# A change to a kernel

A Trainium2 kernel in raw Bass for eight cores. Each change is traced through the code before it is run; then its result is given, and at the end why.

## The inputs

From the reference program:

~~~python
D_MODEL = 2048
BATCH = 1
SEQ = 512
DEPTH = 1
CHUNK = 64
Q_BLOCK = 128
MIX_WIDTH = D_MODEL
RWKV_HEAD_DIM = 64
RWKV_WIDTH = MIX_WIDTH // 2
RWKV_HEADS = RWKV_WIDTH // RWKV_HEAD_DIM
DECAY_LORA = 96
ICLR_LORA = 96
GATE_LORA = 256
GN_EPS = 64e-5
QK_NOPE_DIM = 128
QK_ROPE_DIM = 64
V_HEAD_DIM = 128
MLA_WIDTH = MIX_WIDTH - RWKV_WIDTH
MLA_HEADS = MLA_WIDTH // V_HEAD_DIM
Q_LORA_RANK = 512
KV_LORA_RANK = 256
ROPE_THETA = 10000.0
D_FF = 5632
CONV_WIDTH = 3
NORM_EPS = 1e-6
N_MOD = 6
RWKV_COLS = 3 * RWKV_WIDTH + DECAY_LORA + ICLR_LORA + GATE_LORA
MLA_COLS = Q_LORA_RANK + KV_LORA_RANK + QK_ROPE_DIM
IN_COLS = RWKV_COLS + MLA_COLS
kernel_name = "hybrid_rwkv7_mla_convffn_block"
~~~

The reference program's inputs, by name, type and shape, before any split over the cores:

~~~text
x: float32 [1, 512, 2048]
c: float32 [1, 2048]
positions: int32 [1, 512]
w_mod: float32 [1, 2048, 12288]
b_mod: float32 [1, 12288]
g_pre_mix: float32 [1, 2048]
w_in: float32 [1, 2048, 4352]
mu_shift: float32 [1, 3520]
w0: float32 [1, 1024]
w_decay_up: float32 [1, 96, 1024]
a0: float32 [1, 1024]
w_iclr_up: float32 [1, 96, 1024]
w_gate_up: float32 [1, 256, 1024]
k_k: float32 [1, 1024]
k_a: float32 [1, 1024]
r_k: float32 [1, 16, 64]
ln_x_g: float32 [1, 1024]
ln_x_b: float32 [1, 1024]
q_norm_g: float32 [1, 512]
w_q_up: float32 [1, 512, 1536]
kv_norm_g: float32 [1, 256]
w_kv_up: float32 [1, 256, 2048]
w_out: float32 [1, 2048, 2048]
g_post_mix: float32 [1, 2048]
g_pre_ffn: float32 [1, 2048]
w_ffn_up: float32 [1, 2048, 11264]
conv_w: float32 [1, 3, 11264]
conv_b: float32 [1, 11264]
w_ffn_down: float32 [1, 5632, 2048]
g_post_ffn: float32 [1, 2048]
~~~

## The kernel

This version passes the check below. Parts that the changes do not touch are left out, as marked.

~~~python
import math
from contextlib import ExitStack
import concourse.bass as bass
from concourse import mybir
import numpy as np
F32 = mybir.dt.float32
F32R = mybir.dt.float32r
I32 = mybir.dt.int32
ALU = mybir.AluOpType
ACT = mybir.ActivationFunctionType
AX_X = mybir.AxisListType.X
P = 128
D = 2048
T = 512
KD = D // P
CH = 64
NCH = T // CH
# ... lines 18 to 30 left out
HALO = 2
NT_OWN = CH + HALO
# ... lines 33 to 41 left out
FGROUPS = FF // T
UPU = KD // 2
DNU = T // P
# ... lines 45 to 80 left out
    con = np.zeros((P, NCON), np.float32)
    def put(name, a):
        con[:, CON[name]:CON[name] + a.shape[1]] = a
# ... lines 84 to 119 left out
        at = (nc.sbuf_base + 63) // 64 * 64
        self.h = at
        self.z = self.h + 2 * KD * T * 4
        self.con = self.z + KD * T * 4
# ... lines 124 to 128 left out
    def put(self, name, shape, dtype, offset):
        size = 4
        for n in shape[1:]:
            size *= n
        assert offset + size <= self.end, (name, offset + size - self.end)
        if dtype == F32 and offset >= self.work:
            if self.whole is None:
                self.whole = self.nc.alloc_sbuf_tensor_at("work", [P, (self.end - self.work) // 4], F32,
                                                          offset=self.work)
            start = (offset - self.work) // 4
            view = self.whole[:, start:start + size // 4]
            if len(shape) == 3:
                view = view.rearrange("p (a n) -> p a n", n=shape[2])
            if len(shape) == 4:
                view = view.rearrange("p (a b n) -> p a b n", b=shape[2], n=shape[3])
            return view, (offset + size + 63) // 64 * 64
        return self.nc.alloc_sbuf_tensor_at(name, shape, dtype, offset=offset), (offset + size + 63) // 64 * 64
def build_program(nc, d, out):
    with ExitStack() as ctx:
        mem = Mem(nc)
# ... lines 149 to 158 left out
        m["vec"], at = mem.put("vec", [P, NVEC], F32, at)
        m["mod"], at = mem.put("mod", [P, NMOD], F32, at)
        m["gs"], at = mem.put("gs", [P, 2 * KD], F32, at)
        m["omm"], at = mem.put("omm", [P, 28], F32, at)
# ... lines 163 to 167 left out
        m["persist"] = (mem.end - 3 * NPAIR * NT_OWN * 4) // 64 * 64
        at = m["persist"]
        for name in ("y_rwkv", "rwkv_gate", "rwkv_bonus"):
            m[name], at = mem.put(name, [P, NPAIR, NT_OWN], F32, at)
# ... lines 172 to 178 stand in the diff
def con(m, name, n=None):
    at = CON[name]
    return m["con"][:, at:at + (n or P)]
def vec(m, name, i=0):
    return m["vec"][:, bass.ds(i + VEC[name], 1)]
# ... lines 184 to 187 left out
def over(ap, n):
    w = ap.shape[1]
    return ap.rearrange("p (a w) -> p a w", a=1).broadcast_to([ap.shape[0], n, w])
# ... lines 191 to 199 left out
def rotary_angles(dve, m, s, pos, ang, turns, rest):
# ... lines 201 to 226 left out
    step(dve.tensor_tensor(ang[:], ang[:], rest[:], ALU.add))
# ... lines 228 to 234 left out
SHARE = {"start": 10, "first": 8, "second": 3, "solve": 4, "solved": 5, "chain": 3, "end": 1}
STAGE_PRODUCTS = 4 * UNIT_PRODUCTS
assert sum((SHARE["start"], 5 * SHARE["first"], 5 * SHARE["second"], SHARE["solve"], SHARE["solved"],
            (NCH - 1) * SHARE["chain"], SHARE["end"])) == STAGE_PRODUCTS
# ... lines 239 to 242 left out
def stage_mix(nc, mem, m, d):
    NL = len(LEVELS)
    names = ("con", "c_loaded", "vecs", "valid", "kept", "set", "sig", "silu", "squared", "summed", "root", "rstd",
             "pos", "ang", "sin_in", "sin_out", "consts", "z_scaled", "gs", "made", "masked", "hi", "h_lo",
             "mod_summed", "hi_ready", "lo_ready", "unit_used",
             "own", "scaled", "lat", "gd_turned", "latg", "lat_ready", "latg_ready", "kv",
# ... lines 249 to 255 stand in the diff
            s[f"x_loaded{j}"] = nc.alloc_semaphore(f"mx_x_loaded{j}")
        for j in range(MSLOTS):
# ... lines 258 to 261 left out
        def chunks(ap):
            return ap.rearrange("p (c t) -> p c t", t=CH)
        z, bank = m["z"], m["bank"]
        Kc, Bc, Ac, X, XT, tq = (chunks(z[:, n, :]) for n in range(6))
        low = [z[:, 6 + n, :].rearrange("p (a n) -> p a n", a=4) for n in range(2)]
        sw, L, a, t1, kk, k, t2, v_odd = (z[:, 8 + n, :] for n in range(8))
        y_out, gate, bonus = m["y_rwkv"], m["rwkv_gate"], m["rwkv_bonus"]
        Kt, at = mem.put("mx_Kt", [P, NCH, CH], F32, mem.work)
        Bt, at = mem.put("mx_Bt", [P, NCH, CH], F32, at)
        Vt, at = mem.put("mx_Vt", [P, NCH, CH], F32, at)
        AW, at = mem.put("mx_AW", [P, NCH, P], F32, at)
        MT, at = mem.put("mx_MT", [P, NCH, CH], F32, at)
        AkT, at = mem.put("mx_AkT", [P, NCH, CH], F32, at)
        TU, at = mem.put("mx_TU", [P, NCH, P], F32, at)
        GT, at = mem.put("mx_GT", [P, NCH, CH], F32, at)
# ... lines 277 to 289 stand in the diff
        own, at = mem.put("mx_own", [P, OWN_COLS], F32, at)
        silu, at = mem.put("mx_silu", [P, D], F32, at)
        buf, at = mem.put("mx_mods", [P, MSLOTS, D], F32, at)
        assert at <= m["persist"], at - m["persist"]
        v = (v_even[:], v_odd)
        pos, at = mem.put("mx_pos", [P, T], I32, mem.work)
        ang, at = mem.put("mx_ang", [P, T], F32, at)
        turns, at = mem.put("mx_turns", [P, T], F32, at)
        rest, at = mem.put("mx_rest", [P, T], F32, at)
        tables, at = mem.put("mx_tables", [P, 2, T], F32, at)
        tmp, at = mem.put("mx_h", [P, 4, T], F32, at)
        sq, at = mem.put("mx_sq", [P, 2, T], F32, at)
        rstd, at = mem.put("mx_rstd", [P, T], F32, at)
        valid, at = mem.put("mx_valid", [P, T], F32, at)
        row_c = tmp.rearrange("p a n -> p (a n)")
        HALF = (slice(0, CH), slice(CH, P))
# ... lines 306 to 315 stand in the diff
            c = VEC[name] - VEC["w0"] + p
            return m["half"][:, c:c + 1]
        def omm(c):
# ... lines 319 to 324 stand in the diff
            return d["pieces"][u] if u < PIECES else d["w_in"][u - PIECES]
        def unit_width(u):
            return PIECE if u < PIECES else UNIT
        @blk.sync
        def _(sp):
# ... lines 330 to 347 left out
            sp.dma_start(row_c, d["c_row"].broadcast_to([P, D])).then_inc(s["c_loaded"], 16)
            sp.dma_start(m["vec"][:], d["vec"]).then_inc(s["vecs"], 16)
# ... lines 350 to 377 left out
            for p in range(NPAIR):
                mods = list(range(2 * KD + p * PAIR_MODS + MSLOTS, min(2 * KD + (p + 1) * PAIR_MODS + MSLOTS, MODS)))
                units = [stage_unit(p + 3, j) for j in range(4)]
                after = (2, 4, 5)
                if p == NPAIR - 1:
                    units = list(range(stage_unit(LAST_STAGE, 4), UNITS_IN))
                    after = (1, 3, 3)
# ... lines 385 to 410 left out
        def _(act):
            def round_unit(u):
# ... lines 413 to 416 left out
                act.activation(m["w_hi"][:, u % 2, 0:w], m["w_raw"][:, u % 2, 0:w], ACT.Copy).then_inc(s["hi_ready"], 1)
# ... lines 418 to 424 left out
            def rounded(n):
                act.wait_ge(s["masked"], n + 1)
                act.activation(m["h_hi"][:, n, :], tmp[:, n % 4, :], ACT.Copy).then_inc(s["hi"], 1)
            def squared_keys(q):
                act.wait_ge(s["kv"], 2 * q + 1)
# ... lines 430 to 436 stand in the diff
            def norm_root(q):
                act.wait_ge(s["ss"], q + 1)
# ... lines 439 to 444 left out
            def exponents(q):
                act.wait_ge(s["scan_x"], q + 1)
                if q:
                    act.wait_ge(s["rt"], q)
                act.activation(e_in[:], L[:, LAST], ACT.Exp, scale=-DECAY_C).then_inc(s["e_in"], 1)
                act.activation(dCs[:, q % 2, :], chunks(L)[:, :, CH - 1], ACT.Exp, scale=-DECAY_C).then_inc(s["e_in"], 1)
                act.activation(t1, t1, ACT.Exp, scale=-DECAY_C).then_inc(s["e_ex"], 1)
                act.wait_ge(s["e_in"], 2 * q + 2)
# ... lines 453 to 464 left out
            act.activation(m["unit"][:], con(m, "ident"), ACT.Copy).then_inc(s["consts"], 1)
            act.activation(chunks(m["eyes"][:]), over(con(m, "eye", CH), NCH), ACT.Copy).then_inc(s["consts"], 1)
# ... lines 467 to 484 left out
            for n in range(4):
                act.activation(own[:, n * OCOLS:(n + 1) * OCOLS], bank[3 + n][:, 0:OCOLS], ACT.Copy).then_inc(s["own"], 1)
# ... lines 487 to 490 left out
            act.wait_ge(s["latg"], 2)
            act.activation(latg[:], latg[:], ACT.Sigmoid).then_inc(s["latg_ready"], 1)
# ... lines 493 to 500 left out
            def pair(p):
                q = p + 1
                ahead = q < NPAIR
                def level(l):
                    if l < NL - 1:
                        act.wait_ge(s["xp"], p * (NL - 1) + l + 1)
                        act.activation(X, chunks(b_x[:]), ACT.Copy).then_inc(s["xe"], 1)
                    act.wait_ge(s["xtp"], p * NL + l + 1)
                    act.activation(XT, chunks(b_xt[:]), ACT.Copy).then_inc(s["xte"], 1)
                def turned(n, dst):
                    act.wait_ge(s["tr"], p * 5 + n + 1)
                    act.activation(dst, chunks(b_y[:]), ACT.Copy).then_inc(s["tre"], 1)
                if ahead:
                    squared_keys(q)
                    decay_tanh(q)
                    gate_kept(q)
                level(0)
                turned(0, Vt[:])
# ... lines 519 to 522 left out
                turned(1, AW[:, :, 0:CH])
                round_unit(stage_unit(p + 2, 2))
                level(2)
                turned(2, Kt[:])
# ... lines 527 to 529 left out
                turned(3, Bt[:])
# ... lines 531 to 533 left out
                turned(4, AW[:, :, CH:P])
                level(4)
                if not ahead:
                    round_unit(stage_unit(LAST_STAGE, 5))
                act.wait_ge(s["tu"], 2 * p + 1)
                act.activation(TU[:, 0:4, :], four(b_t[:]), ACT.Copy).then_inc(s["tu_a"], 1)
# ... lines 540 to 546 stand in the diff
                        round_unit(stage_unit(p + 3, 0))
# ... lines 548 to 554 stand in the diff
            for p in range(NPAIR):
                pair(p)
        @blk.vector
        def _(dve):
            scaled = [0]
            def shifted(dst, src, c, name):
                n = dst.shape[1]
                scaled[0] += 1
                dve.tensor_scalar(dst, src, omm(c), None, ALU.mult).then_inc(s["scaled"], 1)
# ... lines 564 to 569 stand in the diff
                dve.tensor_tensor_reduce(buf[:, u % MSLOTS, :], buf[:, u % MSLOTS, :], silu[:], 1.0,
                                         vec(m, "b_mod", c), ALU.mult, ALU.add,
                                         accum_out=m["mod"][:, c:c + 1]).then_inc(s["mod_summed"], 1)
# ... lines 573 to 579 left out
            def keys(f):
# ... lines 581 to 583 left out
                if f < KV_STAGES:
                    shifted(k, b_k[:], 8 + f, "kv")
                else:
                    dve.tensor_copy(z[:, (12, 14)[f - KV_STAGES], :], b_k[:]).then_inc(s["lat_kept"], 1)
            def values(f):
                dve.wait_ge(s["unit_used"], stage_unit(f, 3) + 1 if f else PIECES)
                if f < KV_STAGES:
                    if f >= 2:
                        dve.wait_ge(s["tr"], 5 * (f - 2) + 1)
                        dve.wait_ge(s["bonus"], f - 1)
                    shifted(v[f % 2], b_v[:], 16 + f, "kv")
                else:
# ... lines 596 to 602 stand in the diff
                dve.wait_ge(s["norm_root"], q + 1)
                dve.reciprocal(norms[:], norms[:]).then_inc(s["norm"], 1)
            def decay_sums(q):
                dve.wait_ge(s["sw_in"], q + 1)
                dve.tensor_scalar(sw, sw, 0.5, 0.5, ALU.mult, ALU.add).then_inc(s["sw"], 1)
                dve.wait_ge(s["sw"], q + 1)
                dve.tensor_tensor_scan(L, con(m, "reset", T), sw, 0.0, ALU.mult, ALU.add).then_inc(s["L"], 1)
                dve.wait_ge(s["L"], q + 1)
                dve.tensor_tensor(t1, L, sw, ALU.subtract).then_inc(s["scan_x"], 1)
            def normed_keys(q):
                dve.wait_ge(s["spread"], q + 1)
                dve.scalar_tensor_tensor(out=kk, in0=k, scalar=vec(m, "k_k", q), in1=b_wide[:], op0=ALU.mult,
                                         op1=ALU.mult).then_inc(s["kk"], 1)
            def kept_keys(q):
                dve.wait_ge(s["a_in"], q + 1)
                dve.tensor_scalar(t2, a, -1.0, half_bias("k_a", q), ALU.add, ALU.mult).then_inc(s["t2"], 1)
                dve.wait_ge(s["t2"], q + 1)
                dve.wait_ge(s["kk"], q + 1)
                dve.scalar_tensor_tensor(out=k, in0=t2, scalar=1.0, in1=k, op0=ALU.add, op1=ALU.mult).then_inc(s["k2"], 1)
# ... lines 622 to 628 stand in the diff
            def a_tile(q):
                dve.wait_ge(s["e_ex"], q + 1)
                if q:
                    dve.wait_ge(s["tr"], 5 * (q - 1) + 2)
                dve.scalar_tensor_tensor(out=Ac, in0=chunks(kk), scalar=-1.0, in1=chunks(t1), op0=ALU.mult,
                                         op1=ALU.mult).then_inc(s["ac"], 1)
            def k_tile(q):
                dve.wait_ge(s["e_inv"], q + 1)
                if q:
                    dve.wait_ge(s["tr"], 5 * (q - 1) + 3)
                dve.tensor_tensor(Kc, chunks(k), chunks(L), ALU.mult).then_inc(s["kc"], 1)
            def b_tile(q):
                dve.wait_ge(s["b"], q + 1)
                if q:
                    dve.wait_ge(s["tr"], 5 * (q - 1) + 4)
# ... lines 644 to 650 stand in the diff
            dve.memset(m["eps"][:, 0:1], EPS)
            dve.memset(m["eps"][:, 1:2], GN_EPS)
# ... lines 653 to 658 left out
            dve.tensor_scalar(m["omm"][:], m["vec"][:, VEC["mu"]:VEC["mu"] + 28], -1.0, 1.0, ALU.mult, ALU.add)
            dve.tensor_scalar(m["half"][:], m["vec"][:, VEC["w0"]:VEC["w0"] + 4 * NPAIR], 0.5, None,
# ... lines 661 to 663 left out
            for n in range(KD):
# ... lines 665 to 667 left out
                dve.scalar_tensor_tensor(out=m["gs"][:, n:n + 1], in0=m["mod"][:, KD + n:KD + n + 1], scalar=1.0,
                                         in1=vec(m, "g_pre_mix", n), op0=ALU.add, op1=ALU.mult).then_inc(s["gs"], 1)
# ... lines 670 to 682 left out
            shifted(lat2[:], bank[7][:], 26, "lat")
            shifted(lat3[:], bank[0][:], 27, "lat")
# ... lines 685 to 691 stand in the diff
            inverse_norm(0)
            decay_sums(0)
# ... lines 694 to 703 left out
            values(1)
            def pair(p):
# ... lines 706 to 708 left out
                def after(name, i=0, n=1):
                    dve.wait_ge(s[name], p * n + (i + 1))
                def level(l):
                    after("tp", l, NL)
# ... lines 713 to 732 stand in the diff
                sum_mod(next(mods))
                level(1)
# ... lines 735 to 752 left out
                after("tu", 1, 2)
                dve.tensor_copy(TU[:, 4:NCH, :], four(b_x[:])).then_inc(s["tu_d"], 1)
# ... lines 755 to 764 stand in the diff
                    own_bonus(q)
                sum_mod(next(mods))
# ... lines 767 to 769 left out
                if p + 2 < LAST_STAGE:
                    values(p + 2)
# ... lines 772 to 774 left out
            dve.tensor_copy(own[:, 0:T], b_v[:]).then_inc(s["q_kept"], 1)
            dve.wait_ge(s["q_turned"], 1)
# ... lines 777 to 789 stand in the diff
            def piece(n, i):
                u = 2 * n + i
                pe.wait_ge(s["lo_ready"], u + 1)
                for part in range(3):
                    w, h = split(part)
                    first, last = n == 0 and part == 0, n == KD - 1 and part == 2
                    for j in range(2):
                        pe.matmul(bank[3 + 2 * i + j][:, 0:OCOLS], h[:, n, OWN], w[:, u % 2, j * OCOLS:(j + 1) * OCOLS],
                                  start=first, stop=last)
                    for j in range(2):
                        at_ = 2 * OCOLS + j * P
                        mm = pe.matmul((b_wide, b_small, b_k, b_v)[2 * i + j][:], w[:, u % 2, at_:at_ + P], h[:, n, :],
                                       start=first, stop=last)
                mm.then_inc(s["unit_used"], 1)
            def product(f, x):
# ... lines 805 to 811 left out
                if x % (2 * UNIT_PRODUCTS) == 0:
                    if f < LAST_STAGE:
                        pe.wait_ge(s["kv"], 2 * (f - 1) + 1 + x // (2 * UNIT_PRODUCTS))
                    else:
                        pe.wait_ge(s["lat_kept"], 1 + x // (2 * UNIT_PRODUCTS))
# ... lines 817 to 832 left out
            def small(q):
# ... lines 834 to 839 left out
                for b in range(T // P):
                    at_ = SS_AT.start + 2 * b
# ... lines 842 to 855 left out
            def rk_sum(q):
                pe.wait_ge(s["rk"], q + 1)
                pe.matmul(b_small[:, RK_AT], con(m, "heads"), rkp[:], start=True, stop=True).then_inc(s["rk_sum"], 1)
# ... lines 859 to 893 left out
            def pair(p):
# ... lines 895 to 901 left out
                def after(name, i=0, n=1):
                    pe.wait_ge(s[name], p * n + (i + 1))
# ... lines 904 to 941 stand in the diff
                fill("start")
# ... lines 943 to 977 stand in the diff
                fill("second")
# ... lines 979 to 1013 stand in the diff
                pair(p)
            pe.wait_ge(s["q_kept"], 1)
            for n in range(4):
                mm = pe.transpose(b_small[:, n * P:(n + 1) * P], own[:, n * P:(n + 1) * P], con(m, "ident"))
            mm.then_inc(s["q_turned"], 1)
# ... lines 1019 to 1033 left out
def stage_attention(nc, mem, m, d):
    NT, NH = LATQ + LATKV + 1, 8
# ... lines 1036 to 1039 left out
    with nc.cleanup_on_exit(), ExitStack() as ctx:
        s = {n: nc.alloc_semaphore("at_" + n) for n in names}
        k, at = mem.put("at_k", [P, NH, T], F32, mem.h)
        v, at = mem.put("at_v", [P, T // P, NH * P], F32, at)
        wq, at = mem.put("at_wq", [P, LATQ, 12 * P], F32, at)
        q, at = mem.put("at_q", [P, NH, QB], F32, at)
        qh, at = mem.put("at_qh", [P, NH, QB], F32, at)
        wk, at = mem.put("at_wk", [P, LATKV, NH * P], F32, mem.ring)
        wv, at = mem.put("at_wv", [P, LATKV, NH * P], F32, at)
        tables, at = mem.put("at_tables", [P, 2, T], F32, at)
        rot, at = mem.put("at_rot", [P, 2, T], F32, at)
        sq, _ = mem.put("at_sq", [P, NT - 1, T], F32, mem.h)
        rstd, _ = mem.put("at_rstd", [P, 2, T], F32, mem.h + NH * T * 4)
        pr, at = mem.put("at_pr", [P, 2, T], F32, mem.h + 2 * NH * T * 4)
        pt, at = mem.put("at_pt", [P, 2, T], F32, at)
        qr, at = mem.put("at_qr", [P, 4 * QB], F32, at)
        m["y_mla"], _ = mem.put("y_mla", [P, NH, NT_OWN], F32, mem.ring + 4 * NH * P * 4)
        z, bank, y_mla = m["z"], m["bank"], m["y_mla"]
        late = z[:, KD - 1, :]
        GN = (slice(0, NPAIR // 2), slice(NPAIR // 2, NPAIR))
        y, gate, bonus = m["y_rwkv"], m["rwkv_gate"], m["rwkv_bonus"]
# ... lines 1061 to 1068 left out
        HALF = (slice(0, CH), slice(CH, P))
        OWN = slice(Q0, T)
        PROJ = (3, 4, 5, 7)
# ... lines 1072 to 1075 left out
        def four(ap):
            return ap.rearrange("p (a n) -> p a n", n=P)
# ... lines 1078 to 1181 left out
        def _(act):
# ... lines 1183 to 1198 left out
            dst = [k[:, h, :] for h in range(NH)] + [q[:, 0:4, :], q[:, 4:8, :], qr[:]]
            dst += [v[:, t, half * T:(half + 1) * T] for t in range(T // P) for half in range(2)]
            for n in range(NPROJ):
                act.wait_ge(s["proj"], n + 1)
                src = bank[PROJ[n % 4]][:]
                act.activation(dst[n], four(src) if NH <= n < NH + 2 else src, ACT.Copy).then_inc(s["evac"], 1)
# ... lines 1205 to 1210 left out
            def keep_result(h):
                act.wait_ge(s["out"], h + 1)
                act.activation(y_mla[:, h, :], out_bank(h)[:, OWN0 - Q0:QB], ACT.Copy).then_inc(s["y"], 1)
# ... lines 1214 to 1216 left out
            for h in range(NH):
# ... lines 1218 to 1220 left out
                act.activation(pt[:, h % 2, :], pt_bank(h)[:], ACT.Copy).then_inc(s["pt"], 1)
# ... lines 1222 to 1227 left out
        def _(dve):
            for n in range(2):
                dve.wait_ge(s["gn_mean"], n + 1)
                dve.scalar_tensor_tensor(out=dev[:, GN[n], :], in0=gn_bank(n), scalar=-1.0 / CH, in1=y[:, GN[n], :],
                                         op0=ALU.mult, op1=ALU.add).then_inc(s["gn_dev"], 1)
# ... lines 1233 to 1245 left out
            dve.tensor_tensor(kr, rot[:, 0, :], rot[:, 1, :], ALU.add).then_inc(s["rot_k"], 1)
# ... lines 1247 to 1249 left out
            dve.tensor_tensor(four(rot[:, 0, :]), four(qr[:]), over(cos[:, OWN], 4), ALU.mult).then_inc(s["rot"], 1)
# ... lines 1251 to 1255 left out
            for x in range(2):
                dve.tensor_tensor(pairs[HALF[x], :, x, :], four(rot[:, 0, :])[HALF[x]], four(rot[:, 1, :])[HALF[x]],
                                  ALU.add).then_inc(s["rot"], 1)
# ... lines 1259 to 1261 left out
            for i, (dst, x, factor, op) in enumerate((
# ... lines 1263 to 1266 left out
                dve.tensor_tensor(dst, x, factor, op).then_inc(s["gn_scaled"], 1)
# ... lines 1268 to 1285 left out
def stage_ffn(nc, mem, m, d, out):
# ... lines 1287 to 1293 left out
    with nc.cleanup_on_exit(), ExitStack() as ctx:
        s = {n: nc.alloc_semaphore("ff_" + n) for n in names}
        gm, at = mem.put("ff_gate_m", [P, D], F32, mem.h)
        gf, at = mem.put("ff_gate_f", [P, D], F32, at)
        x1, at = mem.put("ff_x1", [P, D], F32, at)
        tmp, at = mem.put("ff_tmp", [P, D], F32, at)
        h2n, at = mem.put("ff_h2n", [P, D], F32, at)
        h2_lo, _ = mem.put("ff_h2_lo", [P, KD, N], F32R, at)
        h2, at = mem.put("ff_h2", [P, KD, N], F32, at)
        h2_hi, at = mem.put("ff_h2_hi", [P, KD, N], F32R, at)
        u, at = mem.put("ff_u", [P, 2 * T], F32, at)
        gate, at = mem.put("ff_gate", [P, 4, CH], F32, at)
        val, at = mem.put("ff_val", [P, 4, CH], F32, at)
        hid_lo, at = mem.put("ff_hid_lo", [P, 2, 4, N], F32R, at)
        hid, at = mem.put("ff_hid", [P, 2, 4, N], F32, at)
        hid_hi, at = mem.put("ff_hid_hi", [P, 2, 4, N], F32R, at)
        stat, at = mem.put("ff_stat", [P, 32], F32, at)
        inv_diagonal, at = mem.put("ff_inv_diagonal", [P, N], F32, at)
# ... lines 1312 to 1318 left out
        bank = m["bank"]
# ... lines 1320 to 1331 left out
        def wait_lo(eng, n):
            of = [i for i in range(KD, n + 1) if on_pool(i) == on_pool(n)]
            eng.wait_ge(s["w_lo_pool" if on_pool(n) else "w_lo_dve"], len(of))
# ... lines 1335 to 1345 left out
        def _(sp):
# ... lines 1347 to 1353 left out
            for i in range(NB):
                sp.wait_ge(s["x2"], i + 1)
                sp.dma_start(out[:, cols(i)], x1[HALO:N, cols(i)]).then_inc(m["stored"], 16)
# ... lines 1357 to 1364 left out
        def _(pe):
# ... lines 1366 to 1401 left out
            def down(g, units):
                pe.wait_ge(s["hid_lo"], g + 1)
                for i in units:
                    first, last = g == 0 and i == 0, g == FGROUPS - 1 and i == DNU - 1
# ... lines 1406 to 1431 left out
        def _(act):
# ... lines 1433 to 1435 left out
            def root(of, name, col):
                act.wait_ge(s["ss" + of], 1)
                act.activation(stat[0:N, col:col + 1], stat[0:N, col:col + 1], ACT.Sqrt, bias=m["eps"][0:N, 0:1],
                               scale=1.0 / D).then_inc(s["root" + of], 1)
# ... lines 1440 to 1449 left out
            def round_weights(n):
# ... lines 1451 to 1453 left out
                act.activation(w_hi[:, n % HSLOTS, :], m["stream"][SLOT_OF[n]], ACT.Copy).then_inc(s["w_hi"], 1)
            def keep_rows(g):
                act.wait_ge(s["used"], up_unit(g, UPU - 1) + 1)
                for b in range(2):
                    if g:
                        act.wait_ge(s["uturned"], 2 * (g - 1) + b + 1)
                    act.activation(u[0:N, b * T:(b + 1) * T], bank[4 + b][0:N, :], ACT.Copy).then_inc(s["u"], 1)
            def begin_conv(g):
                for b, (tile, at_, w) in enumerate(((gate, "gate_at", 0), (val, "val_at", 4))):
                    act.wait_ge(s["uturned"], 2 * g + b + 1)
                    for j in range(4):
# ... lines 1465 to 1467 left out
                        act.activation(tile[:, j, :], bank[6 + b][:, j * N + HALO:(j + 1) * N], ACT.Identity,
                                       scale=conv(n, w + 2), bias=conv(n, w + 3)).then_inc(s[at_], 1)
            def gelu(g):
                for j in range(4):
                    act.wait_ge(s["gate_c2"], 4 * g + j + 1)
                    act.activation(gate[:, j, :], gate[:, j, :], ACT.Gelu_apprx_tanh).then_inc(s["gelu"], 1)
            def round_hidden(g):
# ... lines 1475 to 1477 left out
                act.activation(hid_hi[:, g % 2], hid[:, g % 2], ACT.Copy).then_inc(s["hid_hi"], 1)
# ... lines 1479 to 1516 left out
        def _(dve):
# ... lines 1518 to 1525 left out
            c0 = 3 * KD
            def inverse(of, first, col, name):
                dve.wait_ge(s["sq" + of], NB)
                dve.tensor_reduce(stat[0:N, col:col + 1], stat[0:N, first:first + NB], AX_X,
                                  ALU.add).then_inc(s["ss" + of], 1)
                dve.wait_ge(s["root" + of], 1)
                dve.reciprocal(stat[0:N, col:col + 1], stat[0:N, col:col + 1]).then_inc(s[name], 1)
                dve.wait_ge(s[name], 1)
            def residual(col, scaled, done):
                for i in range(NB):
                    dve.wait_ge(s[scaled], i + 1)
                    dve.scalar_tensor_tensor(out=x1[0:N, cols(i)], in0=tmp[0:N, cols(i)],
                                             scalar=stat[0:N, col:col + 1], in1=x1[0:N, cols(i)], op0=ALU.mult,
                                             op1=ALU.add).then_inc(s[done], 1)
            def gated(of, gain, scaled):
                for i in range(NB):
                    dve.wait_ge(s["sq" + of], i + 1)
                    dve.tensor_tensor(tmp[0:N, cols(i)], bank[i][0:N, :], gain[0:N, cols(i)],
                                      ALU.mult).then_inc(s[scaled], 1)
# ... lines 1545 to 1552 left out
            dve.tensor_scalar(inv_diagonal[0:N, :], con(m, "ident")[0:N, 0:N], stat[0:N, 13:14], None,
                              ALU.mult).then_inc(s["h2n"], 1)
# ... lines 1555 to 1577 left out
            def convolve(g):
                for b, (tile, at_, c1, c2, w) in enumerate(((gate, "gate_at", "gate_c1", "gate_c2", 0),
                                                            (val, "val_at", "val_c1", "val_c2", 4))):
                    for j in range(4):
                        n = g * 4 + j
                        src = bank[6 + b]
# ... lines 1584 to 1616 left out
def kernel(**inputs):
# ... lines 1618 to 1630 left out
    mu = a["mu_shift"][0]
    pad = zeros(D, 32)
    first = [np.concatenate([w[:, lo[0]:lo[1]], pad, w[:, lo[1]:lo[2]], pad], 1),
# ... lines 1634 to 1672 left out
    for core in range(CORES):
# ... lines 1674 to 1692 left out
~~~

## The check

Each version is built for the chip and then run in the instruction-level simulator with its race detector on. The run must end, and the outputs must be finite and agree with the reference within bounds. A version can fail by a data race, a semaphore race, a deadlock, NaN or inf, wrong values, a read of memory that it has not written, or a refusal by the build. The simulator fills memory that was never written with NaN and refuses most reads of bytes that still belong to an earlier tile. The race detector takes semaphore waits and drains, with what follows from them, as order. Queue order serves between TensorE's matmuls and transposes, except in the row-tile case below; on another engine it does not order a compute instruction's write after an earlier compute instruction's read, whatever the distance. It also counts as data races, when nothing orders them, two engines on one PSUM bank and 32-partition quadrant, reads included; two matmuls from different row tiles of one tiling mode into one bank and quadrant; and two Pool instructions in which different Q7 cores both read or both write the same 16 partitions, the cores being counted from each operand's start partition. A wait on an engine's compute instruction covers its earlier compute instructions. Most reads of SBUF or PSUM bytes last written under another tensor's name are refused, padding included.

## Change 1, to the kernel above

~~~diff
--- before.py
+++ after.py
@@ -172,7 +172,8 @@
         early, _ = mem.put("stream", [P, EARLY_SLOTS, SUNIT], F32, mem.work)
         late, _ = mem.put("stream_late", [P, SLOTS - EARLY_SLOTS, SUNIT], F32, mem.ring)
         m["stream"] = [early[:, n, :] for n in range(EARLY_SLOTS)] + [late[:, n, :] for n in range(SLOTS - EARLY_SLOTS)]
-        m["bank"] = [ctx.enter_context(nc.psum_tensor(f"bank{b}", [P, T], F32)) for b in range(8)]
+        m["psum"] = ctx.enter_context(nc.psum_tensor("banks", [P, 8 * T], F32))
+        m["bank"] = [m["psum"][:, b * T:(b + 1) * T] for b in range(8)]
         stage_mix(nc, mem, m, d)
         stage_attention(nc, mem, m, d)
         stage_ffn(nc, mem, m, d, out)
@@ -249,7 +250,7 @@
              "sq", "small_in", "gate_kept", "r", "norm", "decay_in", "sw_in", "sw", "L", "scan_x", "iclr_in", "a_in",
              "spread", "ss", "norm_root", "kk", "t2", "k2", "rk", "rk_sum", "b", "e_in", "e_ex", "e_inv", "rt", "ac", "kc", "bc", "bonus",
              "prod", "mt", "xtm", "xm", "x0", "xt0", "ak", "rbk", "tp", "t", "xp", "xtp", "xe", "xte", "tr", "tre",
-             "tu", "tu_a", "tu_d", "gt", "g", "r2", "hp", "st", "yp", "y", "q_kept", "q_turned", "lat_kept")
+             "tu", "tu_a", "tu_d", "gt", "g", "r2", "kv_in", "hp", "st", "y_in", "yp", "y", "q_kept", "q_turned", "lat_kept")
     with nc.cleanup_on_exit(), ExitStack() as ctx:
         s = {n: nc.alloc_semaphore("mx_" + n) for n in names}
         for j in range(4):
@@ -277,13 +278,13 @@
         S, at = mem.put("mx_S", [P, NCH, CH], F32, at)
         lat2, at = mem.put("mx_lat2", [P, T], F32, at)
         lat3, at = mem.put("mx_lat3", [P, T], F32, at)
-        latg, at = mem.put("mx_latg", [P, 2, P], F32, at)
+        latg, at = mem.put("mx_latg", [P, 2, NT_OWN], F32, at)
         v_even, at = mem.put("mx_v_even", [P, T], F32, at)
-        RB, at = mem.put("mx_RB", [P, 2, NT_OWN], F32, at)
+        RB, at = mem.put("mx_RB", [P, 4, CH], F32, at)
         R, at = mem.put("mx_R", [P, 2, NT_OWN], F32, at)
         Rp, at = mem.put("mx_Rp", [P, NT_OWN], F32, at)
         rkp = Rp
-        r, at = mem.put("mx_r", [P, P], F32, at)
+        r, at = mem.put("mx_r", [P, NT_OWN], F32, at)
         e_in, at = mem.put("mx_e_in", [P, NT_OWN], F32, at)
         dCs, at = mem.put("mx_dC", [P, 2, NCH], F32, at)
         norms, at = mem.put("mx_norms", [P, T // P * 2], F32, at)
@@ -306,10 +307,18 @@
         OWN = slice(Q0, T)
         LAST = slice(OWN0, T)
         IN_OWN = slice(OWN0 - Q0, QB)
+        IN_LAST = {NCH - 2: slice(0, HALO), NCH - 1: slice(HALO, NT_OWN)}
         OCOLS = OWN_COLS // 4
         b_small, b_k, b_v, b_t, b_x, b_xt, b_y, b_wide = (bank[n] for n in range(8))
-        R_AT, GATE_AT, SS_AT, RK_AT = slice(0, P), slice(P, 2 * P), slice(2 * P, 2 * P + 8), slice(272, 272 + NT_OWN)
+        R_AT, GATE_AT, SS_AT, RK_AT = slice(0, P), slice(P, P + NT_OWN), slice(2 * P, 2 * P + 8), slice(272, 272 + NT_OWN)
         blk = ctx.enter_context(nc.Block())
+        def of_heads(first, at_, width=CH):
+            both = m["psum"][:, first * T:(first + 2) * T].rearrange("p (g n) -> p g n", g=2)[:, :, at_:at_ + 4 * CH]
+            return both.rearrange("p g (j t) -> p j g t", t=CH)[:, :, :, 0:width]
+        def by_head(tile):
+            return tile.rearrange("p (j g) t -> p j g t", g=2)
+        def head_masks(name):
+            return con(m, name, CH).rearrange("p (a b w) -> p a b w", a=1, b=1).broadcast_to([P, NCH // 2, 2, CH])
         def four(b):
             return b.rearrange("p (c t) -> p c t", t=P)
         def half_bias(name, p):
@@ -319,6 +328,8 @@
             return m["omm"][:, c:c + 1]
         def stage_unit(f, j):
             return PIECES + 4 * (f - 1) + j
+        def of_chunk(c, g):
+            return 2 * (c // 2) + g
         def mod_col(u):
             return u % 2 * KD + u // 2 if u < 2 * KD else u
         def unit_source(u):
@@ -430,7 +441,7 @@
                 act.activation(t2, k, ACT.Square, scale=vec(m, "k_k", q)).then_inc(s["sq"], 1)
             def gate_kept(q):
                 act.wait_ge(s["small_in"], q + 1)
-                act.activation(gate[:, q, :], b_small[:, GATE_AT][:, IN_OWN], ACT.Copy).then_inc(s["gate_kept"], 1)
+                act.activation(gate[:, q, :], b_small[:, GATE_AT], ACT.Copy).then_inc(s["gate_kept"], 1)
             def decay_tanh(q):
                 act.wait_ge(s["decay_in"], q + 1)
                 act.activation(sw, b_wide[:], ACT.Tanh, bias=half_bias("w0", q), scale=0.5).then_inc(s["sw_in"], 1)
@@ -540,7 +551,10 @@
                 if not ahead:
                     round_unit(stage_unit(LAST_STAGE, 6))
                 for c in range(NCH - 1):
-                    act.wait_ge(s["hp"], p * (NCH - 1) + c + 1)
+                    if c:
+                        act.wait_ge(s["hp"], p * (NCH - 2) + c)
+                    else:
+                        act.wait_ge(s["kv_in"], p * (NCH - 1) + 1)
                     src = (b_y if c % 2 == 0 else b_t)[:, 0:CH]
                     act.activation(S[:, c + 1, :], src, ACT.Copy, scale=dCs[:, p % 2, c:c + 1]).then_inc(s["st"], 1)
                     if ahead and c == 2:
@@ -548,7 +562,8 @@
                     if not ahead and c in (0, 2, 4):
                         round_unit(stage_unit(LAST_STAGE, 7 + c // 2))
                 act.wait_ge(s["yp"], p + 1)
-                act.activation(y_out[:, p, :], b_x[:, 0:NT_OWN], ACT.Copy).then_inc(s["y"], 1)
+                for of, b in zip(IN_LAST.values(), (b_x, b_xt)):
+                    act.activation(y_out[:, p, of], b[:, of], ACT.Copy).then_inc(s["y"], 1)
                 if ahead:
                     round_unit(stage_unit(p + 3, 1))
             act.wait_ge(s["kept"], 16)
@@ -564,6 +579,12 @@
                 dve.wait_ge(s["scaled"], scaled[0])
                 dve.scalar_tensor_tensor(out=dst[:, 1:n], in0=src[:, 0:n - 1], scalar=vec(m, "mu", c), in1=dst[:, 1:n],
                                          op0=ALU.mult, op1=ALU.add).then_inc(s[name], 1)
+            def shifted_last(dst, src, c, name):
+                scaled[0] += 1
+                dve.tensor_scalar(dst, src[:, IN_OWN], omm(c), None, ALU.mult).then_inc(s["scaled"], 1)
+                dve.wait_ge(s["scaled"], scaled[0])
+                dve.scalar_tensor_tensor(out=dst, in0=src[:, IN_OWN.start - 1:IN_OWN.stop - 1], scalar=vec(m, "mu", c),
+                                         in1=dst, op0=ALU.mult, op1=ALU.add).then_inc(s[name], 1)
             def sum_mod(u):
                 c = mod_col(u)
                 dve.wait_ge(s[f"mod_landed{u % MSLOTS}"], 16 * (u // MSLOTS + 1))
@@ -596,7 +617,7 @@
                     dve.tensor_copy(z[:, 13, :], b_v[:]).then_inc(s["lat_kept"], 1)
             def own_r(q):
                 dve.wait_ge(s["gate_kept"], q + 1)
-                shifted(r[:], b_small[:, R_AT], q, "r")
+                shifted_last(r[:], b_small[:, R_AT], q, "r")
             def norm(q):
                 dve.tensor_scalar(norms[:], b_small[:, SS_AT], 1e-24, None, ALU.max).then_inc(s["ss"], 1)
             def inverse_norm(q):
@@ -622,7 +643,7 @@
             def own_rk(q):
                 dve.wait_ge(s["k2"], q + 1)
                 dve.wait_ge(s["r"], q + 1)
-                dve.scalar_tensor_tensor(out=rkp[:], in0=r[:, IN_OWN], scalar=vec(m, "r_k", q), in1=k[:, LAST],
+                dve.scalar_tensor_tensor(out=rkp[:], in0=r[:], scalar=vec(m, "r_k", q), in1=k[:, LAST],
                                          op0=ALU.mult, op1=ALU.mult).then_inc(s["rk"], 1)
             def learned(q):
                 dve.scalar_tensor_tensor(out=a, in0=a, scalar=1.0, in1=kk, op0=ALU.add, op1=ALU.mult).then_inc(s["b"], 1)
@@ -644,7 +665,7 @@
                 dve.scalar_tensor_tensor(out=Bc, in0=chunks(a), scalar=0.5, in1=chunks(L), op0=ALU.mult,
                                          op1=ALU.mult).then_inc(s["bc"], 1)
             def r_tile(q):
-                dve.tensor_tensor(R[:, q % 2, :], r[:, IN_OWN], e_in[:], ALU.mult).then_inc(s["rt"], 1)
+                dve.tensor_tensor(R[:, q % 2, :], r[:], e_in[:], ALU.mult).then_inc(s["rt"], 1)
             def own_bonus(q):
                 dve.wait_ge(s["rk_sum"], q + 1)
                 dve.tensor_tensor(bonus[:, q, :], b_small[:, RK_AT], v[q % 2][:, LAST], ALU.mult).then_inc(s["bonus"], 1)
@@ -685,7 +706,7 @@
             keys(0)
             dve.wait_ge(s["gd_turned"], 1)
             for n in range(2):
-                shifted(latg[:, n, :], bank[3][:, n * P:(n + 1) * P], 24 + n, "latg")
+                shifted_last(latg[:, n, :], bank[3][:, n * P:(n + 1) * P], 24 + n, "latg")
             values(0)
             own_r(0)
             norm(0)
@@ -713,20 +734,22 @@
                     dve.tensor_tensor(tq, chunks(b_t[:]), over(con(m, f"m{LEVELS[l]}", CH), NCH),
                                       ALU.mult).then_inc(s["t"], 1)
                 after("prod", 0, 4)
-                dve.tensor_tensor(MT[:], chunks(b_t[:]), over(con(m, "below", CH), NCH), ALU.mult).then_inc(s["mt"], 1)
-                dve.tensor_tensor(XT, chunks(b_t[:]), over(con(m, "m1t", CH), NCH), ALU.mult).then_inc(s["xtm"], 1)
+                dve.tensor_tensor(by_head(MT[:]), of_heads(3, 0), head_masks("below"), ALU.mult).then_inc(s["mt"], 1)
+                dve.tensor_tensor(by_head(XT), of_heads(3, 0), head_masks("m1t"), ALU.mult).then_inc(s["xtm"], 1)
                 after("prod", 1, 4)
-                dve.tensor_tensor(X, chunks(b_xt[:]), over(con(m, "m1", CH), NCH), ALU.mult).then_inc(s["xm"], 1)
+                dve.tensor_tensor(by_head(X), of_heads(3, 4 * CH), head_masks("m1"), ALU.mult).then_inc(s["xm"], 1)
                 after("xm")
                 dve.tensor_tensor(X, X, over(con(m, "eye", CH), NCH), ALU.add).then_inc(s["x0"], 1)
                 after("xtm")
                 dve.tensor_tensor(XT, XT, over(con(m, "eye", CH), NCH), ALU.add).then_inc(s["xt0"], 1)
                 after("prod", 2, 4)
-                dve.tensor_tensor(AkT[:], chunks(b_x[:]), over(con(m, "below", CH), NCH), ALU.mult).then_inc(s["ak"], 1)
+                dve.tensor_tensor(by_head(AkT[:]), of_heads(5, 0), head_masks("below"), ALU.mult).then_inc(s["ak"], 1)
+                after("prod", 3, 4)
+                for h, width, of in ((HALF[0], HALO, slice(0, HALO)), (HALF[1], CH, slice(HALO, NT_OWN))):
+                    for g, b in enumerate((b_xt, b_y)):
+                        dve.tensor_tensor(RB[h, 2 * g:2 * g + 2, 0:width], chunks(b[:])[h, 4:6, 0:width],
+                                          over(con(m, "upto", NT_OWN)[h, of], 2), ALU.mult).then_inc(s["rbk"], 1)
                 level(0)
-                after("prod", 3, 4)
-                dve.tensor_tensor(RB[:], b_y[:, 0:2 * NT_OWN].rearrange("p (x t) -> p x t", x=2),
-                                  over(con(m, "upto", NT_OWN), 2), ALU.mult).then_inc(s["rbk"], 1)
                 if ahead:
                     own_r(q)
                     norm(q)
@@ -755,10 +778,12 @@
                 if ahead:
                     k_tile(q)
                 after("gt")
-                dve.tensor_tensor(GT[:, 1:NCH - 1, :], chunks(b_xt[:])[:, 1:NCH - 1, :], over(con(m, "eye", CH), NCH - 2),
-                                  ALU.add).then_inc(s["g"], 1)
-                for at_, of in ((slice(0, HALO), slice(0, HALO)), (slice(HALO, NT_OWN), slice(T - CH, T))):
-                    dve.tensor_tensor(Rp[:, at_], R[:, p % 2, at_], b_xt[:, of], ALU.add).then_inc(s["r2"], 1)
+                for odd, b in enumerate((b_xt, b_x)):
+                    dve.tensor_tensor(GT[:, 2 - odd:NCH - 1:2, :], chunks(b[:])[:, 1 - odd:4 - odd, :],
+                                      over(con(m, "eye", CH), 3), ALU.add).then_inc(s["g"], 1)
+                for (c, of), b in zip(IN_LAST.items(), (b_xt, b_x)):
+                    dve.tensor_tensor(Rp[:, of], R[:, p % 2, of], b[:, 4 * CH:4 * CH + of.stop - of.start],
+                                      ALU.add).then_inc(s["r2"], 1)
                 if ahead:
                     b_tile(q)
                     r_tile(q)
@@ -777,13 +802,26 @@
             dve.tensor_copy(z[:, 8:12, OWN], four(b_small[:])).then_inc(s["lat_kept"], 1)
         @blk.tensor
         def _(pe):
-            def by_head(out, lhsT, rhs, start, stop):
-                for h in HALF:
-                    mm = pe.matmul(out[h], lhsT[h], rhs[h], start=start, stop=stop)
+            def crossed(c):
+                return (c, 0), (c + 1, 1), (c, 1), (c + 1, 0)
+            def by_tokens(b, lhsT, rhs, start=True):
+                for c0 in range(0, NCH, 2):
+                    for c, g in crossed(c0):
+                        h, n = HALF[c % 2], of_chunk(c, g)
+                        mm = pe.matmul(b[h, n * CH:(n + 1) * CH], lhsT[h, n, :], rhs[h, n, :], start=start,
+                                       stop=start or c0 == NCH - 2)
                 return mm
-            def each(b, lhsT, rhs, start=True):
-                for c in range(NCH):
-                    mm = by_head(b[:, c * CH:(c + 1) * CH], lhsT[:, c, :], rhs(c), start, start or c == NCH - 1)
+            def of_channels(banks, at_, lhsT, rhs):
+                for c0 in range(0, NCH, 2):
+                    for c, g in crossed(c0):
+                        n = at_ + c // 2 * CH
+                        mm = pe.matmul(banks[g][HALF[c % 2], n:n + CH], lhsT[HALF[g], c, :], rhs[HALF[g], c, :],
+                                       start=True, stop=True)
+                return mm
+            def to_channels(out, lhsT, rhs, c, start, stop):
+                for g in range(2):
+                    h, n = HALF[c % 2], of_chunk(c, g)
+                    mm = pe.matmul(out[HALF[g]], lhsT[h, n, :], rhs(h, n), start=start, stop=stop)
                 return mm
             def split(part):
                 return ((m["w_hi"], m["h_hi"]), (m["w_hi"], m["h_lo"]), (m["w_lo"], m["h_hi"]))[part]
@@ -904,38 +942,41 @@
                 def turn(n, tile):
                     if n:
                         after("tre", n - 1, 5)
-                    each(b_y, tile, lambda c: con(m, "eye", CH)).then_inc(s["tr"], 1)
+                    for j in range(T // P):
+                        mm = pe.transpose(b_y[:, j * P:(j + 1) * P], tile[:, j * P:(j + 1) * P], con(m, "ident"))
+                    mm.then_inc(s["tr"], 1)
                 def begin(l):
                     pe.matmul(b_t[:], m["unit"][:], m["eyes"][:], start=True, stop=False)
                     if l:
                         after("xe", l - 1, NL - 1)
                     else:
                         after("x0")
-                    each(b_t, MT, lambda c: X[:, c, :], False).then_inc(s["tp"], 1)
+                    by_tokens(b_t, MT, X, False).then_inc(s["tp"], 1)
                 def finish(l):
                     if l:
                         after("xte", l - 1, NL)
                     else:
                         after("xt0")
-                        after("ak")
+                        after("rbk", 3, 4)
                     after("t", l, NL)
                     if l < NL - 1:
-                        each(b_x, XT, lambda c: tq[:, c, :]).then_inc(s["xp"], 1)
-                    each(b_xt, tq, lambda c: XT[:, c, :]).then_inc(s["xtp"], 1)
+                        by_tokens(b_x, XT, tq).then_inc(s["xp"], 1)
+                    by_tokens(b_xt, tq, XT).then_inc(s["xtp"], 1)
                 after("ac")
                 after("bc")
                 after("kc")
                 after("rt")
                 if p:
-                    pe.wait_ge(s["y"], p)
+                    pe.wait_ge(s["y"], 2 * p)
                     pe.wait_ge(s["r2"], 2 * p)
-                each(b_t, Bc, lambda c: Ac[:, c, :]).then_inc(s["prod"], 1)
-                each(b_xt, Ac, lambda c: Bc[:, c, :]).then_inc(s["prod"], 1)
-                each(b_x, Kc, lambda c: Ac[:, c, :]).then_inc(s["prod"], 1)
+                of_channels((b_t, b_x), 0, Bc, Ac).then_inc(s["prod"], 1)
+                of_channels((b_t, b_x), 4 * CH, Ac, Bc).then_inc(s["prod"], 1)
+                of_channels((b_xt, b_y), 0, Kc, Ac).then_inc(s["prod"], 1)
                 for n, tile in enumerate((Bc, Kc)):
-                    for c, of in ((NCH - 2, slice(0, HALO)), (NCH - 1, slice(HALO, NT_OWN))):
-                        out_ = b_y[:, n * NT_OWN + of.start:n * NT_OWN + of.stop]
-                        mm = by_head(out_, tile[:, c, :], R[:, p % 2, of], True, True)
+                    for c, g in crossed(NCH - 2):
+                        of, at_ = IN_LAST[c], (4 + n) * CH
+                        mm = pe.matmul((b_xt, b_y)[g][HALF[c % 2], at_:at_ + of.stop - of.start], tile[HALF[g], c, :],
+                                       R[HALF[g], p % 2, of], start=True, stop=True)
                 mm.then_inc(s["prod"], 1)
                 if ahead:
                     decay(q)
@@ -943,35 +984,35 @@
                 if ahead:
                     small(q)
                 after("xtm")
+                after("xm")
                 begin(0)
                 fill("first")
                 finish(0)
-                after("rbk")
-                turn(0, chunks(v[p % 2]))
+                turn(0, v[p % 2])
                 if ahead:
                     iclr(q)
                 fill("second")
                 begin(1)
                 fill("first")
-                turn(1, Ac)
+                turn(1, z[:, 2, :])
                 finish(1)
                 if ahead:
                     spread(q)
                 fill("second")
                 begin(2)
                 fill("first")
-                turn(2, Kc)
+                turn(2, z[:, 0, :])
                 finish(2)
                 fill("second")
                 begin(3)
                 fill("first")
-                turn(3, Bc)
+                turn(3, z[:, 1, :])
                 finish(3)
                 fill("second")
                 begin(4)
                 fill("first")
                 after("tre", 3, 5)
-                each(b_y, AkT, lambda c: Vt[:, c, :]).then_inc(s["tr"], 1)
+                by_tokens(b_y, AkT, Vt).then_inc(s["tr"], 1)
                 finish(4)
                 if ahead:
                     rk_sum(q)
@@ -979,35 +1020,50 @@
                 fill("solve")
                 after("xte", NL - 1, NL)
                 after("tre", 4, 5)
-                for n, b in enumerate((b_t, b_x)):
-                    for c in range(4 * n, 4 * n + 4):
-                        mm = by_head(four(b[:])[:, c - 4 * n, :], XT[:, c, :], AW[:, c, :], True, True)
+                for i, b in enumerate((b_t, b_x)):
+                    for c0 in (4 * i, 4 * i + 2):
+                        for c, g in crossed(c0):
+                            h, n = HALF[c % 2], of_chunk(c, g)
+                            mm = pe.matmul(four(b[:])[h, n - 4 * i, :], XT[h, n, :], AW[h, n, :], start=True, stop=True)
                     mm.then_inc(s["tu"], 1)
                 fill("solved")
                 after("tu_a")
                 after("tu_d")
-                for c in range(1, NCH - 1):
-                    by_head(b_xt[:, c * CH:(c + 1) * CH], TU[:, c, 0:CH], Bt[:, c, :], True, True)
-                by_head(b_xt[:, 0:HALO], TU[:, NCH - 2, 0:CH], RB[:, 0, 0:HALO], True, True)
-                by_head(b_xt[:, T - CH:T], TU[:, NCH - 1, 0:CH], RB[:, 0, HALO:NT_OWN], True, True)\
-                    .then_inc(s["gt"], 1)
+                for c0 in range(1, NCH - 1, 2):
+                    for c, g in crossed(c0):
+                        h, n = HALF[c % 2], of_chunk(c, g)
+                        pe.matmul((b_xt, b_x)[c % 2][HALF[g], c // 2 * CH:(c // 2 + 1) * CH], TU[h, n, 0:CH], Bt[h, n, :],
+                                  start=True, stop=True)
+                for c, g in crossed(NCH - 2):
+                    h, n = HALF[c % 2], of_chunk(c, g)
+                    w = IN_LAST[c].stop - IN_LAST[c].start
+                    mm = pe.matmul((b_xt, b_x)[c % 2][HALF[g], 4 * CH:4 * CH + w], TU[h, n, 0:CH], RB[h, 2 * g, 0:w], start=True, stop=True)
+                mm.then_inc(s["gt"], 1)
                 for c in range(NCH - 1):
-                    h = (b_y if c % 2 == 0 else b_t)[:, 0:CH]
-                    by_head(h, Kt[:, c, :], Vt[:, c, :], True, False)
-                    mm = by_head(h, Bt[:, c, :], TU[:, c, CH:P], False, c == 0)
+                    out_ = (b_y if c % 2 == 0 else b_t)[:, 0:CH]
+                    to_channels(out_, Kt, lambda h, n: Vt[h, n, :], c, True, False)
+                    mm = to_channels(out_, Bt, lambda h, n: TU[h, n, CH:P], c, False, c == 0)
+                    mm.then_inc(s["kv_in"], 1)
                     if c:
                         if c == 1:
-                            after("g")
+                            after("g", 1, 2)
+                        after("kv_in", c, NCH - 1)
                         after("st", c - 1, NCH - 1)
-                        mm = by_head(h, GT[:, c, :], S[:, c, :], False, True)
-                    mm.then_inc(s["hp"], 1)
+                        for h in HALF:
+                            mm = pe.matmul(out_[h], GT[h, c, :], S[h, c, :], start=False, stop=True)
+                        mm.then_inc(s["hp"], 1)
                     fill("chain")
                 after("r2", 1, 2)
-                for c, of in ((NCH - 2, slice(0, HALO)), (NCH - 1, slice(HALO, NT_OWN))):
-                    by_head(b_x[:, of], Vt[:, c, :], RB[:, 1, of], True, False)
-                    by_head(b_x[:, of], TU[:, c, CH:P], RB[:, 0, of], False, False)
+                for c, of in IN_LAST.items():
+                    w, out_ = of.stop - of.start, (b_x, b_xt)[c % 2][:, of]
+                    to_channels(out_, Vt, lambda h, n: RB[h, 2 * (n % 2) + 1, 0:w], c, True, False)
+                    to_channels(out_, TU[:, :, CH:P], lambda h, n: RB[h, 2 * (n % 2), 0:w], c, False, False)\
+                        .then_inc(s["y_in"], 1)
+                for c, of in IN_LAST.items():
+                    after("y_in", c - (NCH - 2), 2)
                     after("st", c - 1, NCH - 1)
-                    mm = by_head(b_x[:, of], S[:, c, :], Rp[:, of], False, True)
+                    for h in HALF:
+                        mm = pe.matmul((b_x, b_xt)[c % 2][h, of], S[h, c, :], Rp[h, of], start=False, stop=True)
                 mm.then_inc(s["yp"], 1)
                 fill("end")
             for p in range(NPAIR):
~~~

### Trace

1. The hunks in order.
   - PSUM becomes one tensor `banks` [128, 4096], with `m["bank"]` as slices of 512 columns.
   - Semaphores `kv_in` and `y_in` are added.
   - `latg` and `r` shrink to 66 columns. `RB` becomes [P,4,64].
   - `IN_LAST`, a shorter `GATE_AT`, `of_heads`, `by_head`, `head_masks` and `of_chunk` are added.
   - ACT: `gate_kept` reads 66 columns. The chain waits on `kv_in` or `hp`. `y` is two copies, from `b_x` and `b_xt`.
   - DVE: `shifted_last` is added for `r` and `latg`. `own_rk` and `r_tile` read all of `r`. MT, XT, X and AkT are read through `of_heads`. RB is written by four instructions before `level(0)`. GT and Rp come from two banks.
   - PE: `by_tokens`, `of_channels` and `to_channels` are added. Turns become 128-wide transposes. The products, TU, GT, chain and final sums are re-laid, with changed waits.

2. PSUM size: 8*512*4 = 16384 bytes per partition, which is the whole of PSUM. Slice `b` is exactly one 2 KiB bank, so each matmul output stays in one bank. `b_small, b_k, b_v, b_t, b_x, b_xt, b_y, b_wide` are banks 0 to 7, so `b_t`=3, `b_x`=4, `b_xt`=5, `b_y`=6.

3. `shifted_last`: T-66=446 and Q0=384, so `IN_OWN` is 62:128. It takes source columns 62..127 and, for the shift term, 61..126. These are the values the old `shifted` left in those columns, and column 61 exists. The self-read of `dst` follows a wait on `scaled`. The producer of `GATE_AT` is left out. Closed for the printed lines.

4. Layout of the products. `of_channels(banks, at_, ...)` writes `banks[g][HALF[c % 2], at_ + c//2*64 ...]` from rows `HALF[g]`. For c0=0 the order is (0,0),(1,1),(0,1),(1,0). For c0=6, chunk 7 with g=1 goes to half 1, columns at_+192. Bank `g` receives only row tile `g`, so two row tiles never meet in one bank here. `of_heads(3, 0)` is `m["psum"][:, 1536:2560]` viewed as [P, j, g, 64], and `by_head` puts (j,g) at 2j+g, which is `of_chunk`. Values agree. VectorE takes one PSUM input and one SBUF mask, both starting at partition 0. The pattern has three free dimensions, 4x2x64, which fits if the Trainium skill's "three 3-D patterns" for this layout counts free dimensions, as its encoding (start address plus step and count pairs, partitions apart) suggests.

5. Does anything keep PE out of those banks while DVE reads them? PE issues
   `of_channels((b_t, b_x), 0, Bc, Ac).then_inc(s["prod"], 1)`
   `of_channels((b_t, b_x), 4 * CH, Ac, Bc).then_inc(s["prod"], 1)`
   with no wait between them. At p=0 DVE runs `after("prod", 0, 4)`, which is `wait_ge(prod, 1)`. The first group alone satisfies it. DVE then reads `of_heads(3, 0)`, banks 3 and 4, all 128 partitions, for MT and again for XT. PE's second group writes banks 3 and 4, columns 256:512, both halves. PE has no wait between its first group and its second that depends on this DVE read, and DVE's wait for the second group, `after("prod", 1, 4)`, stands after both reads. So the DVE reads and eight PE writes are unordered. The columns are disjoint, but the PSUM page ("PSUM bank collisions raise a hardware error") says that a different address in the same bank and quadrant still collides. In the old code the first product was in `b_t` and the second in `b_xt`, so this overlap did not exist. This suspicion leads to a failure.

6. The same shape occurs again. `after("prod", 2, 4)` is `prod >= 3`, after which AkT reads `of_heads(5, 0)`, banks 5 and 6. PE's fourth group writes `(b_xt, b_y)[g]` at columns (4+n)*64 with no wait after the third. DVE is later in its queue here, so overlap in time is less likely, but nothing orders the pair. For X, `prod >= 2` reads banks 3 and 4 while the third group writes 5 and 6. PE's next write to bank 3 is in `begin(0)`, behind `after("xtm")` and `after("xm")`. X closes.

7. RB: half 0 takes chunk 6 with width 2 and mask columns 0:2. Half 1 takes chunk 7 with width 64 and mask columns 2:66. Slot 2g is Bc and 2g+1 is Kc, as `chunks(b[:])[h, 4:6]` gives. The four `rbk` increments meet `after("rbk", 3, 4)` in `finish(0)`, which also covers the earlier `ak` on the same engine. `turn(0)` writes `b_y` after that. The unwritten tail of RB half 0 is never read, since `0:w` has w=2. Closed.

8. Turns: a transpose of block j puts tokens of chunks 2j and 2j+1 on the two halves, with channels of head g at j*128+g*64, which is slot 2j+g. Closed.

9. GT: c=1 writes `b_x` columns 0:64, c=2 `b_xt` 64:128, c=5 `b_x` 128:192, c=6 `b_xt` 192:256. DVE reads chunks 1:4 of `b_xt` into GT 2,4,6 and 0:3 of `b_x` into 1,3,5. Each bank takes one row tile. Earlier contents were read before `tu_d` and before `xte`, both waited. DVE reads only after `gt`, which follows every write. Closed.

10. Chain: even c uses `b_y` with row tile 0, odd c `b_t` with row tile 1. The state product then writes half `h` from row tile `h`, which does change row tile on one half. `after("kv_in", c, NCH - 1)` is 7p+c+1, met only when the group of c has completed. At c=1 it is 2, at c=6 it is 7. ACT waits `kv_in` 7p+1 at c=0 and `hp` 6p+c later, six increments per pair, matching. Reuse at c+2 follows the wait on `st` of c. Closed.

11. Final sums: `after("r2", 1, 2)` frees `b_x` and `b_xt`. `y_in` gives 2p+1 and 2p+2 before the row tile changes. `yp` follows both, `y` gets two increments, and the next pair waits `2 * p`. Closed.

12. Weighing: no build refusal or deadlock follows from the printed lines, and the indices give the right values. The fault met first is step 5 at pair 0, where DVE reads of banks 3 and 4 are unordered with the second product group into the same banks and quadrants. It rests on a missing order and not on timing, and PE goes straight on to that group. The AkT read repeats it. The forecast is that the race detector reports a PSUM bank conflict.

Verdict before the run: it fails with a data race (chance of passing: 4 in 100).

### Result

The version failed with a data race.

~~~text
PsumBankConflict: PSUM bank conflict (core 0): DVE READ(banks) and the earlier PE WRITE(banks) both use PSUM bank 3, partitions 0-31, and nothing orders them: the earlier instruction is PE instruction #545 and engine DVE is only synchronized with PE instructions through #532.
Prior Instruction I-3139 :  PE Matmult out=[dt.float32@banks_set+1984:[[4096, 64], [1, 64]]] in=[dt.float32@z_54_set+896:[[8192, 64], [1, 64]], dt.float32@z_54_set+1408:[[8192, 64], [1, 64]]] start_tensor_calc=True stop_tensor_calc=True tile_size=(64, 64) tile_position=(0, 0) 
Current Instruction I-1787 : DVE TensorTensor wait:S[mx_prod]>=1 out=[dt.float32@work_64_set+2560:[[19102, 128], [1, 512]]] in=[dt.float32@banks_set+1536:[[4096, 128], [64, 4], [512, 2], [1, 64]], dt.float32@con_55_set+384:[[1797, 128], [0, 4], [0, 2], [1, 64]]] op=AluOpType.mult  update:S[mx_mt]++1
~~~

## Why change 1 failed

Another version passed the same check. Against the failing version:

~~~diff
--- before.py
+++ after.py
@@ -733,18 +733,16 @@
                     after("tp", l, NL)
                     dve.tensor_tensor(tq, chunks(b_t[:]), over(con(m, f"m{LEVELS[l]}", CH), NCH),
                                       ALU.mult).then_inc(s["t"], 1)
-                after("prod", 0, 4)
+                after("prod", 1, 4)
                 dve.tensor_tensor(by_head(MT[:]), of_heads(3, 0), head_masks("below"), ALU.mult).then_inc(s["mt"], 1)
                 dve.tensor_tensor(by_head(XT), of_heads(3, 0), head_masks("m1t"), ALU.mult).then_inc(s["xtm"], 1)
-                after("prod", 1, 4)
                 dve.tensor_tensor(by_head(X), of_heads(3, 4 * CH), head_masks("m1"), ALU.mult).then_inc(s["xm"], 1)
                 after("xm")
                 dve.tensor_tensor(X, X, over(con(m, "eye", CH), NCH), ALU.add).then_inc(s["x0"], 1)
                 after("xtm")
                 dve.tensor_tensor(XT, XT, over(con(m, "eye", CH), NCH), ALU.add).then_inc(s["xt0"], 1)
-                after("prod", 2, 4)
+                after("prod", 3, 4)
                 dve.tensor_tensor(by_head(AkT[:]), of_heads(5, 0), head_masks("below"), ALU.mult).then_inc(s["ak"], 1)
-                after("prod", 3, 4)
                 for h, width, of in ((HALF[0], HALO, slice(0, HALO)), (HALF[1], CH, slice(HALO, NT_OWN))):
                     for g, b in enumerate((b_xt, b_y)):
                         dve.tensor_tensor(RB[h, 2 * g:2 * g + 2, 0:width], chunks(b[:])[h, 4:6, 0:width],
@@ -806,10 +804,10 @@
                 return (c, 0), (c + 1, 1), (c, 1), (c + 1, 0)
             def by_tokens(b, lhsT, rhs, start=True):
                 for c0 in range(0, NCH, 2):
-                    for c, g in crossed(c0):
+                    for at_, (c, g) in enumerate(crossed(c0)):
                         h, n = HALF[c % 2], of_chunk(c, g)
                         mm = pe.matmul(b[h, n * CH:(n + 1) * CH], lhsT[h, n, :], rhs[h, n, :], start=start,
-                                       stop=start or c0 == NCH - 2)
+                                       stop=start or c0 == NCH - 2 and at_ > 1)
                 return mm
             def of_channels(banks, at_, lhsT, rhs):
                 for c0 in range(0, NCH, 2):
~~~

The message names the DVE TensorTensor that waits `S[mx_prod]>=1` and updates `mx_mt`: the MT instruction, `dve.tensor_tensor(by_head(MT[:]), of_heads(3, 0), ...)`. Its input starts at `banks_set+1536` with a step of 512 and a count of 2, so it reads banks 3 and 4. The PE matmul writes `banks_set+1984` = 1536 + 448, which is bank 3, columns 448:512. That is the last slot of `of_channels((b_t, b_x), 4 * CH, Ac, Bc)`, since 4*64 + 3*64 = 448. The wait `after("prod", 0, 4)` covers only the first group, and PE issues the second with no wait. The change put both products into the same two banks, where each had its own bank before.

The rule comes from the check and the PSUM page: two engines may not use one bank and quadrant unordered, even at disjoint columns. The repair's `after("prod", 1, 4)` in front of MT cures the pair. `after("prod", 3, 4)` in front of AkT does the same for banks 5 and 6, against the fourth group. Both are real orders, since PE's next writes there wait on `xtm`, `xm` or `rbk`. In the calls with `start=False`, the passing version also sets `stop` in `by_tokens` only on the last matmul of each half. The message does not concern that flag, and those matmuls are issued after the reported one, so this hunk does not remove the reported pair.

A chip is exposed too: by the Trainium skill's PSUM page, overlapping accesses raise `PSUM_COLLISION`, and the colliding read mostly returns wrong data. Not run on a chip.

The trace in hindsight. Step 5 decided it: `prod >= 1` is met by the first group while the second still writes banks 3 and 4. Step 6 named the second place, AkT at `prod >= 3` against the fourth group in banks 5 and 6; the passing version no longer has it, as it waits for `prod` 4 there. No run shows that place failing by itself.

One count is wrong: step 5 says that eight PE writes are unordered with the reads of banks 3 and 4. The second group has sixteen matmuls, eight into bank 3 and eight into bank 4, so sixteen are unordered. The verdict does not depend on the count. The trace also did not examine the `stop` flag of `by_tokens`, which the passing version changes; no run shows what that flag does by itself. Step 4 left the count of free dimensions conditional; the message prints the operand with three, 4x2x64, built and simulated. Step 3 noted that the producer of `GATE_AT` is left out. The passing run leaves steps 7 to 11 standing in the simulator.

To carry over. When a change moves several PE products into shared PSUM banks, check for each reader on another engine that every product written to a bank and quadrant it reads, not only the product whose columns it reads, is either covered by its wait or held back by a PE wait on that reader.
